# A change to a kernel

A Trainium2 kernel in Tile. Each change is traced through the code before it is run; then its result is given, and at the end why.

## The inputs

From the reference program:

~~~python
D_MODEL = 1024
BATCH = 1
SEQ = 256
DEPTH = 2
N_MIXERS = 2
A_CONFIGS = ((128, 1), (512, 4), (2048, 16))
A_GROUPS = len(A_CONFIGS)
A_HEADS = 16
A_HEAD_DIM = D_MODEL // A_HEADS
A_WIDTH = A_HEADS * A_HEAD_DIM
N_BUCKETS = 32
MAX_DISTANCE = 2048
B_HEADS = 4
B_DK = D_MODEL // 2 // B_HEADS
B_DV = D_MODEL // B_HEADS
B_QK = B_HEADS * B_DK
B_V = B_HEADS * B_DV
B_GATE_RANK = 16
B_TAU = 16.0
B_CHUNK = 64
B_IN = 2 * B_QK + B_V + B_GATE_RANK + B_V
D_FF = 2816
CONV_W = 3
EPS = 1e-6
NEG_INF = -1e30
N_A = (DEPTH + 1) // 2
N_B = DEPTH // 2
kernel_name = "hybrid_dilated_gla_convffn"
_drawn_inputs = setup_inputs
def setup_inputs(seed: int = 0) -> dict:
    key = jax.random.key(seed)
    ks = jax.random.split(key, 24)
    f32 = jnp.float32
    nrm = lambda k, shape, s: jax.random.normal(k, shape, f32) * s
    D = D_MODEL
    return {
        "x": nrm(ks[0], (BATCH, SEQ, D), 1.0),
        "c": nrm(ks[1], (BATCH, D), 1.0),
        "w_in_a": nrm(ks[2], (N_A, D, A_GROUPS * 3 * A_WIDTH), D ** -0.5),
        "w_out_a": nrm(ks[3], (N_A, A_WIDTH, D), A_WIDTH ** -0.5),
        "rel_bias": nrm(ks[4], (N_BUCKETS, A_GROUPS * A_HEADS), 0.5),
        "w_in_b": nrm(ks[5], (N_B, D, B_IN), D ** -0.5),
        "w_gate_b": nrm(ks[6], (N_B, B_GATE_RANK, B_QK), B_GATE_RANK ** -0.5),
        "b_gate_b": nrm(ks[7], (N_B, B_QK), 0.1),
        "gnorm_b": 1.0 + nrm(ks[8], (N_B, B_DV), 0.02),
        "w_out_b": nrm(ks[9], (N_B, B_V, D), B_V ** -0.5),
        "norm_mix": 1.0 + nrm(ks[10], (DEPTH, D), 0.02),
        "norm_ffn": 1.0 + nrm(ks[11], (DEPTH, D), 0.02),
        "w_ada": nrm(ks[12], (DEPTH, D, 6 * D), 0.5 * D ** -0.5),
        "b_ada": nrm(ks[13], (DEPTH, 6 * D), 0.02),
        "w_up": nrm(ks[14], (DEPTH, D, 2 * D_FF), D ** -0.5),
        "conv_w": nrm(ks[15], (DEPTH, CONV_W, 2 * D_FF), CONV_W ** -0.5),
        "conv_b": nrm(ks[16], (DEPTH, 2 * D_FF), 0.02),
        "w_down": nrm(ks[17], (DEPTH, D_FF, D), D_FF ** -0.5),
        "norm_final": 1.0 + nrm(ks[18], (D,), 0.02),
    }
def setup_inputs(seed=0):
    import zlib
    import numpy as np
    out = dict(_drawn_inputs(seed))
    spreads = {}
    factors = {'b_gate_b': 6.001,
     'gnorm_b': 8.0,
     'norm_mix': 6.756,
     'norm_ffn': 6.659,
     'conv_b': 6.834,
     'norm_final': 2.894}
    for name, (base, spread) in spreads.items():
        noise = np.random.default_rng([zlib.crc32(name.encode()), seed]).standard_normal(out[name].shape)
        drawn = base * np.exp(spread * noise) if base else spread * noise
        out[name] = __import__('jax').numpy.asarray(drawn.astype(out[name].dtype))
    for name, factor in factors.items():
        out[name] = (out[name] * factor).astype(out[name].dtype)
    return out
~~~

## The kernel

This version passes the check below.

~~~python
import math
from contextlib import ExitStack, contextmanager
import numpy as np
import concourse.bass as bass
import concourse.tile as tile
from concourse import mybir
from concourse.masks import make_identity
from concourse._compat import with_exitstack
F32 = mybir.dt.float32
EXP_LN = "natural_log_exp_and_others"
F32R = mybir.dt.float32r
U32 = mybir.dt.uint32
AF = mybir.ActivationFunctionType
ALU = mybir.AluOpType
P = 128
D = 1024
T = 256
KT = D // P
E = 64
NPAIR = 8
NG = 3
FF = 2816
NFF = FF // P
NH_B = 4
CH = 64
EPS = 1e-6
NEG = -1e30
CONFIGS = ((128, 1), (512, 4), (2048, 16))
N_BUCKETS = 32
MAX_DISTANCE = 2048
ROWS = ((0, 512), (2, 128), (1, 128))
NROW = 768
KEYS = T + 2 * CH
C_BADA = 0
C_NMIX = C_BADA + 96
C_NFFN = C_NMIX + 16
C_NFIN = C_NFFN + 16
C_BG = C_NFIN + 8
C_GN = C_BG + 4
C_CW = C_GN + 2
C_CB = C_CW + 2 * 3 * 44
C_END = C_CB + 2 * 44
ADA_ORDER = [x for kt in range(KT) for x in ((0, kt), (1, kt))]
ADA_ORDER += [(2, kt) for kt in range(KT)]
ADA_ORDER += [x for kt in range(KT) for x in ((3, kt), (4, kt))]
ADA_ORDER += [(5, kt) for kt in range(KT)]
@with_exitstack
def trunk(ctx: ExitStack, tc: tile.TileContext, I, out):
    nc = tc.nc
    PSUM = bass.MemoryType.PSUM
    const = ctx.enter_context(tc.tile_pool(name="const", bufs=1))
    state = ctx.enter_context(tc.tile_pool(name="state", bufs=1))
    wraw = ctx.enter_context(tc.tile_pool(name="wraw", bufs=4))
    wspl = ctx.enter_context(tc.tile_pool(name="wspl", bufs=3))
    tmp = ctx.enter_context(tc.tile_pool(name="tmp", bufs=3))
    psum = ctx.enter_context(tc.tile_pool(name="psum", bufs=2, space=PSUM))
    dram = ctx.enter_context(tc.tile_pool(name="dram", bufs=1, space=bass.MemoryType.DRAM))
    cycle = iter("pstpstst" * 1000)
    def bank(name="ps", tag=None):
        tag = tag or next(cycle)
        return psum.tile([P, 512], F32, tag=tag, name=name, bufs={"p": 2, "s": 3, "t": 3}[tag])
    mm = nc.tensor.matmul
    def exp_ln_after(last):
        with tc.issue_after(last.ins):
            nc.scalar.preload_act_table_set(EXP_LN)
    c_row = wspl.tile([P, 2048], F32, tag="whi", name="c_row")
    nc.sync.dma_start(c_row[:1, :D], I["c"])
    x_all = state.tile([P, KT, T], F32, name="x_all")
    x = [x_all[:, kt, :] for kt in range(KT)]
    for i in range(2):
        nc.sync.dma_start(x_all[:, 4 * i : 4 * i + 4, :], I["xT"][:, 4 * i : 4 * i + 4, :])
    small = const.tile([P, C_END], F32, name="small")
    nc.sync.dma_start(small[:, :C_CW], I["small"][:, :C_CW])
    def col(at):
        return small[:, at : at + 1]
    ones_d = const.tile([P, P], F32, name="ones_d")
    nc.vector.memset(ones_d, 1.0 / D)
    eps = const.tile([P, 1], F32, name="eps")
    nc.vector.memset(eps, EPS)
    ident = const.tile([P, P], F32, name="ident")
    make_identity(nc, ident)
    c_bc = const.tile([P, D], F32, name="c_bc")
    for n in range(2):
        ps = bank("cb", "t")
        mm(ps, ones_d[:1, :], c_row[:1, 512 * n : 512 * n + 512], start=True, stop=True)
        silu = nc.scalar.activation(c_bc[:, 512 * n : 512 * n + 512], ps, AF.Silu, scale=float(D))
    exp_ln_after(silu)
    mod = {}
    def ada_chunk(l, n, engines="vv"):
        raw = wraw.tile([P, 2048], F32, tag="raw", name="ada_raw")
        nc.sync.dma_start(raw, I["w_ada"][l, n])
        for s in range(2):
            piece, kt = ADA_ORDER[2 * n + s]
            dot = tmp.tile([P, 1], F32, tag="dot", name="dot", bufs=4)
            w = raw[:, D * s : D * s + D]
            if engines[s] == "v":
                nc.vector.tensor_tensor_reduce(
                    w, w, c_bc, op0=ALU.mult, op1=ALU.add, scale=1.0, scalar=0.0, accum_out=dot,
                )
            else:
                nc.gpsimd.tensor_tensor(w, w, c_bc, op=ALU.mult)
                nc.scalar.activation(w, w, AF.Identity, accum_out=dot)
            m = state.tile([P, 1], F32, tag=f"mod{l}{piece}{kt}", name="mod")
            b = col(C_BADA + 48 * l + 8 * piece + kt)
            if piece in (1, 4):
                g = col((C_NMIX if piece == 1 else C_NFFN) + 8 * l + kt)
                sc = tmp.tile([P, 1], F32, tag="sc", name="sc", bufs=4)
                nc.vector.tensor_scalar(sc, dot, b, 1.0, op0=ALU.add, op1=ALU.add)
                nc.vector.tensor_tensor(m, sc, g, op=ALU.mult)
            else:
                nc.vector.tensor_tensor(m, dot, b, op=ALU.add)
            mod[l, piece, kt] = m
    last_load = [None]
    def split(src, n, dmas=1):
        raw = wraw.tile([P, 2048], F32, tag="raw", name="raw")
        for i in range(dmas):
            c = slice(n * i // dmas, n * (i + 1) // dmas)
            last_load[0] = nc.sync.dma_start(raw[:, c], src[:, c])
        hi = wspl.tile([P, 2048], F32R, tag="whi", name="whi")
        lo = wspl.tile([P, 2048], F32R, tag="wlo", name="wlo")
        for i in range(0, n, n // 2):
            c = slice(i, i + n // 2)
            nc.scalar.copy(hi[:, c], raw[:, c])
        for i in range(0, n, n // 2):
            c = slice(i, i + n // 2)
            nc.vector.tensor_tensor(lo[:, c], raw[:, c], hi[:, c].bitcast(F32), op=ALU.subtract)
        return hi, lo
    def mm3(ps, a, b, start, stop):
        mm(ps, a[0], b[0], start=start, stop=False)
        mm(ps, a[0], b[1], start=False, stop=False)
        return mm(ps, a[1], b[0], start=False, stop=stop)
    def hpart(name, dt, n=KT):
        return [state.tile([P, T], dt, tag=f"{name}{k}", name=name) for k in range(n)]
    norm_ops = []
    def rstd_of(squares, n=D, tag=None):
        ps = bank("ms", tag)
        for i, sq in enumerate(squares):
            a = mm(ps[:, :T], ones_d, sq, start=(i == 0), stop=(i == len(squares) - 1))
        ln = tmp.tile([P, T], F32, tag="ln", name="ln", bufs=2)
        nc.scalar.activation(ln, ps[:, :T], AF.Ln, bias=eps[:, 0:1], scale=D / n)
        r = tmp.tile([P, T], F32, tag="rstd", name="rstd", bufs=2)
        norm_ops[:] = a, nc.scalar.activation(r, ln, AF.Exp, scale=-0.5)
        return r
    sums = {}
    def add_square(kt):
        sq = tmp.tile([P, T], F32, tag="sq", name="sq")
        i = nc.scalar.activation(sq, x[kt], AF.Square)
        part = 0 if kt < 3 else 1 if kt < 7 else 2
        if kt in (0, 3, 7):
            sums[part] = sq
        else:
            acc = tmp.tile([P, T], F32, tag="sqacc", name="sqacc")
            (nc.gpsimd if kt < 3 else nc.vector).tensor_tensor(acc, sums[part], sq, op=ALU.add)
            sums[part] = acc
        if kt < 6:
            squared[0] = i
    def shift(pool, columns):
        pad = pool.tile([P, columns], F32, tag=f"pad{len(pads)}", name="pad")
        pads.append(pad)
    pads = []
    shift(state, 16)
    h_hi, h_lo = hpart("hhi", F32R), hpart("hlo", F32R)
    shift(state, 16)
    def by_residue(ap):
        return ap.rearrange("p (i r) -> p r i", r=4)
    def in_order(ap):
        return ap.rearrange("p (r i) -> p i r", r=4)
    def grouped(ap):
        return ap.rearrange("p (r i) -> p r i", r=4)
    def as_tokens(ap):
        return ap.rearrange("p (i r) -> p i r", r=4)
    chain = {}
    squared = [None, None]
    @contextmanager
    def behind(*those):
        with ExitStack() as st:
            for i in those:
                st.enter_context(tc.issue_after(i.ins))
            yield
    def normed(l, sub, r, kt):
        xr = tmp.tile([P, T], F32, tag="xr", name="xr")
        a, sh = mod[l, 3 * sub + 1, kt], mod[l, 3 * sub, kt]
        nc.vector.scalar_tensor_tensor(xr, x[kt], a[:, 0:1], r, op0=ALU.mult, op1=ALU.mult)
        src, hi, lo = xr[:, :], h_hi[kt][:, :], h_lo[kt][:, :]
        if (l, sub) == (0, 0):
            src, hi, lo = by_residue(src), grouped(hi), grouped(lo)
        i = nc.scalar.activation(hi, src, AF.Identity, bias=sh[:, 0:1])
        j = nc.vector.scalar_tensor_tensor(
            lo, src, sh[:, 0:1], hi.bitcast(F32), op0=ALU.add, op1=ALU.subtract
        )
        chain[kt] = chain[7] = i, j
        return h_hi[kt], h_lo[kt]
    def keep_warm(n):
        ps = bank("warm")
        for i in range(n):
            mm(ps[:, :P], ones_d, ones_d, start=True, stop=True)
    def all_normed(l, sub):
        r = rstd_of([sums[0], sums[1], sums[2]])
        with behind(norm_ops[0]):
            keep_warm(6)
        return [normed(l, sub, r, kt) for kt in range(KT)]
    def residual(l, sub, kt, ps):
        g = mod[l, 3 * sub + 2, kt]
        i = nc.vector.scalar_tensor_tensor(x[kt], ps, g[:, 0:1], x[kt], op0=ALU.mult, op1=ALU.add)
        if kt < 6:
            squared[1] = i
    def parts(w, at, n=P):
        return w[0][:, at : at + n], w[1][:, at : at + n]
    tab = const.tile([33, 48], F32, name="tab")
    nc.sync.dma_start(tab[:32, :], I["rel_bias"])
    nc.vector.memset(tab[32:33, :], 1.0)
    oh = wspl.tile([P, 2048], F32, tag="whi", name="oh")
    nc.sync.dma_start(oh[:33, :NROW], I["onehot"])
    rows_d = dram.tile([16, NROW], F32, name="rows_d")
    at_pool = tc.tile_pool(name="att", bufs=2)
    att = at_pool.__enter__()
    rows = att.tile([16, NROW], F32, tag="pt", name="rows")
    def load_bias(u):
        b = att.tile([P, KEYS + 3], F32, tag="bias", name="bias")
        r = rows_d[:, :]
        for hh in range(2):
            own, at = slice(CH * hh, CH * hh + CH), r.offset + (2 * u + hh) * NROW
            nc.sync.dma_start(b[own, 2 * CH :], bass.AP(r.tensor, at, [[4, CH], [1, T + 3]]))
            nc.sync.dma_start(b[own, 0 : 2 * CH].rearrange("p (g x) -> p g x", g=2),
                              bass.AP(r.tensor, at + 512, [[1, CH], [P, 2], [1, CH]]))
        return b[:, :]
    sq = wspl.tile([P, 2048], F32, tag="wlo", name="sq").rearrange("p (k t) -> p k t", k=KT)
    nc.vector.tensor_tensor(sq[:, 0:4, :], x_all[:, 0:4, :], x_all[:, 0:4, :], op=ALU.mult)
    nc.scalar.activation(sq[:, 4:8, :], x_all[:, 4:8, :], AF.Square)
    for n in (4, 2, 1):
        nc.vector.tensor_tensor(sq[:, 0:n, :], sq[:, 0:n, :], sq[:, n : 2 * n, :], op=ALU.add)
    r = rstd_of([sq[:, 0, :]])
    w0, h = [], []
    for kt in range(KT):
        ada_chunk(0, kt)
        h.append(normed(0, 0, r, kt))
        w0.append(split(I["w0"][kt], 15 * P, dmas=1 if kt else 2))
    with behind(*norm_ops):
        at = 0
        for g, n in ROWS:
            ps = bank("rows", "s")
            c = slice(at, at + n)
            mm(ps[:16, :n], tab[:, 16 * g : 16 * g + 16], oh[:33, c], start=True, stop=True)
            nc.scalar.copy(rows[:, c], ps[:16, :n])
            at += n
    with tc.issue_after(last_load[0].ins):
        nc.sync.dma_start(rows_d, rows)
        nc.sync.dma_start(small[:, C_CW:], I["small"][:, C_CW:])
    o_hi, o_lo = [], []
    rest = [(0, n) for n in range(8, 24)] + [(1, n) for n in range(24)]
    def next_ada():
        if rest:
            ada_chunk(*rest.pop(0))
    def attend(u, q, k, v, bias):
        m = tmp.tile([P, 16], F32, tag="m", name="m")
        prob = [att.tile([P, KEYS + 3], F32, tag="prob", name="prob", bufs=6) for _ in range(4)]
        pt = att.tile([P, 4, KEYS], F32, tag="pt", name="pt")
        heads = [slice(E * hh, E * hh + E) for hh in range(2)]
        def shared(s, r):
            n = T + r + r % 2
            for i, (a, b) in enumerate(((0, 0), (1, 0), (0, 1))):
                mm(s[:, 0:n], q[0][a][:, r].rearrange("p a b -> p (a b)"), k[0][b][:, 0:n], start=(i == 0), stop=(i == 2))
        def dilated(s, r):
            own = slice(CH * r, CH * r + CH)
            for g in (1, 2):
                at = T + r + CH * (g - 1)
                for e in heads:
                    mm(s[e, at : at + CH], q[g][e, own], k[g][e, own], start=True, stop=True)
        for h in range(2):
            s = [bank("s", "s") for _ in range(2)]
            shared(s[0], 2 * h)
            dilated(s[0], 2 * h)
            shared(s[1], 2 * h + 1)
            dilated(s[1], 2 * h + 1)
            for i in range(2):
                r = 2 * h + i
                back = bass.AP(bias.tensor, bias.offset + KEYS - 1 + r, [bias.ap[0], [-1, KEYS + r]])
                nc.vector.tensor_tensor_reduce(
                    prob[r][:, 0 : KEYS + r], s[i][:, 0 : KEYS + r], back,
                    op0=ALU.add, op1=ALU.max, scale=1.0, scalar=-3e38, accum_out=m[:, r : r + 1],
                )
        for h in range(2):
            rs = slice(2 * h, 2 * h + 2)
            nc.vector.tensor_scalar(m[:, 4:8][:, rs], m[:, 0:4][:, rs], -1.0, None, op0=ALU.mult)
            for r in (2 * h, 2 * h + 1):
                c = prob[r][:, 0 : KEYS + r]
                nc.scalar.activation(c, c, AF.Exp, bias=m[:, 4 + r : 5 + r], accum_out=m[:, 8 + r : 9 + r])
            nc.vector.reciprocal(m[:, 12:16][:, rs], m[:, 8:12][:, rs])
            for r in (2 * h, 2 * h + 1):
                f = m[:, 12 + r : 13 + r]
                pn = att.tile([P, KEYS], F32, tag="pn", name="pn", bufs=3)
                nc.vector.tensor_scalar(grouped(pn[:, 0:T]), by_residue(prob[r][:, 0:T]), f, None, op0=ALU.mult)
                nc.vector.tensor_scalar(pn[:, T:KEYS], prob[r][:, T + r : KEYS + r], f, None, op0=ALU.mult)
                t = bank("t", "t")
                for j in range(3):
                    c = slice(P * j, P * j + P)
                    nc.tensor.transpose(t[:, c], pn[:, c], ident)
                (nc.vector.tensor_copy if r % 2 else nc.scalar.copy)(pt[:, r, :], t[:, 0:KEYS])
        po = bank("po", "t")
        for n in range(2):
            for hh, e in enumerate(heads):
                mm(grouped(po[e, :T]), v[n][:, e], pt[:, :, P * n + E * hh : P * n + E * hh + E], start=(n == 0), stop=False)
        for r in range(4):
            for hh, e in enumerate(heads):
                at = P * (r % 2) + P + E * hh
                mm(po[e, CH * r : CH * r + CH], v[r // 2][:, at : at + E],
                   pt[:, r, T + E * hh : T + E * hh + E], start=False, stop=(r == 3))
        hi = att.tile([P, T], F32R, tag=f"ohi{u}", name="ohi", bufs=1)
        lo = att.tile([P, T], F32R, tag=f"olo{u}", name="olo", bufs=1)
        src, hv, lv = in_order(po[:, :T]), as_tokens(hi), as_tokens(lo)
        nc.scalar.copy(hv, src)
        nc.vector.tensor_tensor(lv, src, hv.bitcast(F32), op=ALU.subtract)
        o_hi.append(hi)
        o_lo.append(lo)
    def evacuate(q, k, g, pq, pk):
        if g:
            nc.scalar.mul(q[g], pq, 0.125)
            return nc.vector.tensor_copy(k[g], pk)
        qh, ql = q[0]
        for hh in range(2):
            own = slice(E * hh, E * hh + E)
            nc.scalar.mul(qh[own, :, hh, :], grouped(pq[own]), 0.125)
            nc.vector.scalar_tensor_tensor(ql[own, :, hh, :], grouped(pq[own]), 0.125, qh[own, :, hh, :].bitcast(F32),
                                           op0=ALU.mult, op1=ALU.subtract)
        pk = in_order(pk)
        kh, kl = (as_tokens(z[:, 0:T]) for z in k[0])
        nc.scalar.copy(kh, pk)
        return nc.vector.tensor_tensor(kl, pk, kh.bitcast(F32), op=ALU.subtract)
    def by_group(v, pv, n):
        copy = (nc.scalar.copy, nc.vector.tensor_copy)[n]
        top, low = slice(0, CH), slice(CH, P)
        copy(v[top, 0 : 2 * P], pv[top, 0 : 2 * P])
        copy(v[low, :].rearrange("p (g x) -> p g x", g=3)[:, ::2, :], pv[low, 0 : 3 * P].rearrange("p (g x) -> p g x", g=3)[:, ::2, :])
        nc.scalar.copy(v[low, P : 2 * P], pv[top, 2 * P : 3 * P])
        nc.scalar.copy(v[top, 2 * P : 3 * P], pv[low, P : 2 * P])
    q_pair = [[att.tile([P, 4, 2, CH], F32R, tag=f"q0{i}{j}", name="q", bufs=1) for j in range(2)] for i in range(2)]
    for z in q_pair[0] + q_pair[1]:
        nc.gpsimd.memset(z.bitcast(F32), 0.0)
    for u in range(NPAIR):
        with tc.issue_after(last_load[0].ins):
            bias = load_bias(u)
        q = [q_pair[u % 2]]
        k = [[att.tile([P, T + 4], F32R, tag=f"k0{i}", name="k") for i in range(2)]]
        for z in k[0]:
            nc.gpsimd.memset(z[:, T:].bitcast(F32), 0.0)
        for g in (1, 2):
            q.append(att.tile([P, T], F32, tag=f"q{g}", name="q"))
            k.append(att.tile([P, T], F32, tag=f"k{g}", name="k"))
        v = [att.tile([P, NG * P], F32, tag=f"v{t}", name="v") for t in range(2)]
        if u == 0:
            b0 = [bank("pqk", tg) for tg in "ssspp"]
            pqk = [b[:, T * i : T * i + T] for b in b0[:3] for i in range(2)]
            pv = b0[3:]
            b1 = [bank("pqk", "t") for _ in range(3)]
            pqk1 = [b[:, T * i : T * i + T] for b in b1 for i in range(2)]
            for kt in range(KT):
                s, e = kt == 0, kt == KT - 1
                for i in range(2 * NG):
                    mm3(pqk[i][:, :T], parts(w0[kt], P * i), h[kt], s and i % 2 == 0, e and i % 2 == 1)
                wv = parts(w0[kt], 6 * P, NG * P)
                for t in range(2):
                    ht = [y[:, P * t : P * t + P] for y in h[kt]]
                    mm3(pv[t][:, : NG * P], ht, wv, s, e)
                for i in range(2 * NG):
                    mm3(pqk1[i], parts(w0[kt], 9 * P + P * i), h[kt], s and i % 2 == 0, e and i % 2 == 1)
        if u < 2:
            for g in range(NG):
                evacuate(q, k, g, (pqk, pqk1)[u][2 * g], (pqk, pqk1)[u][2 * g + 1])
        else:
            for g in range(NG):
                w = split(I["wqk"][u - 2, g], 2048)
                pqk = bank("pqk", "p")
                pq, pk = pqk[:, :T], pqk[:, T:]
                for kt in range(KT):
                    s, e = kt == 0, kt == KT - 1
                    mm3(pq[:, :T], parts(w, 2 * P * kt), h[kt], s, False)
                    mm3(pk[:, :T], parts(w, 2 * P * kt + P), h[kt], False, e)
                with behind(evacuate(q, k, g, pq, pk)):
                    next_ada()
        if u > 0:
            pv = [bank("pv", "p") for _ in range(2)]
            for half in range(2):
                with behind(*chain[7]):
                    w = split(I["wv"][u - 1, half], 1536)
                for k4 in range(4):
                    kt = 4 * half + k4
                    wv = parts(w, 384 * k4, 384)
                    for t in range(2):
                        ht = [y[:, P * t : P * t + P] for y in h[kt]]
                        mm3(pv[t][:, :384], ht, wv, kt == 0, kt == KT - 1)
        for n in range(2):
            by_group(v[n], pv[n], n)
        attend(u, q, k, v, bias)
        if u == 1:
            for n in range(2):
                next_ada()
    o = list(zip(o_hi, o_lo))
    def project(src, o, l, sub):
        ends = []
        for n in range(4):
            w = split(src[n], 2048)
            ps = [bank("py", "ppst"[n])] * 2
            if n == 3:
                ps[1] = bank("py", "s")
            order = [(kt, i) for kt in range(KT) for i in range(2)]
            if n == 3:
                order.sort(key=lambda x: x[1])
            for kt, i in order:
                with behind(*(ends[n - 2 :][:1] if (n, kt) == (2, 2) else ())):
                    e = mm3(ps[i][:, T * i : T * i + T], parts(w, 2 * P * kt + P * i), o[kt],
                            kt == 0 and (n == 3 or i == 0), kt == KT - 1 and (n == 3 or i == 1))
            ends.append(e)
            for i in range(2):
                residual(l, sub, 2 * n + i, ps[i][:, T * i : T * i + T])
                add_square(2 * n + i)
    project(I["w_out_a"], o, 0, 0)
    at_pool.__exit__(None, None, None)
    def ffn(l):
        h = all_normed(l, 1)
        with tc.tile_pool(name=f"ffn{l}", bufs=2) as pool:
            g_hi = [pool.tile([P, T], F32R, tag=f"ghi{i}", name="ghi", bufs=1) for i in range(NFF)]
            g_lo = [pool.tile([P, T], F32R, tag=f"glo{i}", name="glo", bufs=1) for i in range(NFF)]
            for i in range(NFF):
                with behind(*(squared[:1], chain[3], chain[7])[min(i, 2)]):
                    w = split(I["w_up"][l, i], 2048)
                pab = bank("pab")
                pu = [pab[:, :T], pab[:, T:]]
                for kt in range(KT):
                    for s in range(2):
                        mm3(pu[s][:, :T], parts(w, 2 * P * kt + P * s), h[kt], kt == 0 and s == 0, kt == KT - 1 and s == 1)
                ab = []
                for s in range(2):
                    f = i + NFF * s
                    cw = [col(C_CW + 132 * l + 44 * j + f) for j in range(3)]
                    r = pool.tile([P, T], F32, tag=f"r{s}", name="r")
                    u = pu[s]
                    nc.scalar.activation(r, u[:, :T], AF.Identity, scale=cw[2], bias=col(C_CB + 44 * l + f))
                    nc.vector.scalar_tensor_tensor(r[:, 1:T], u[:, 0 : T - 1], cw[1], r[:, 1:T],
                                                   op0=ALU.mult, op1=ALU.add)
                    nc.vector.scalar_tensor_tensor(r[:, 2:T], u[:, 0 : T - 2], cw[0], r[:, 2:T],
                                                   op0=ALU.mult, op1=ALU.add)
                    ab.append(r)
                sa = pool.tile([P, T], F32, tag="sa", name="sa")
                silu = nc.scalar.activation(sa, ab[0], AF.Silu)
                g32 = pool.tile([P, T], F32, tag="g32", name="g32")
                nc.vector.tensor_tensor(g32, sa, ab[1], op=ALU.mult)
                nc.scalar.copy(g_hi[i], g32)
                nc.vector.tensor_tensor(g_lo[i], g32, g_hi[i].bitcast(F32), op=ALU.subtract)
                if i % (3, 5)[l] == 2 and i < 20:
                    with behind(*chain[7]):
                        next_ada()
            exp_ln_after(silu)
            for f2 in range(0, KT, 2):
                pd = [bank("pd") for _ in range(2)]
                for half, f in ((0, 0), (0, 1), (1, 0), (1, 1)):
                    w = split(I["w_down"][l, f2 + f, half], 11 * P)
                    for j in range(11):
                        i = 11 * half + j
                        mm3(pd[f][:, :T], parts(w, P * j), (g_hi[i], g_lo[i]), i == 0, i == NFF - 1)
                for f in range(2):
                    residual(l, 1, f2 + f, pd[f][:, :T])
                    add_square(f2 + f)
                    if l == 1 and f2 + f < KT - 1:
                        nc.scalar.mul(x[f2 + f], x[f2 + f], col(C_NFIN + f2 + f))
                    if l == 0 and f2 < 6:
                        next_ada()
    ffn(0)
    gl_pool = tc.tile_pool(name="gla", bufs=1)
    gla = gl_pool.__enter__()
    def gt(shape, name, dt=F32, bufs=1, tag=None):
        return gla.tile(shape, dt, tag=tag or name, name=name, bufs=bufs)
    nbg = gt([P, NH_B], "nbg")
    nc.vector.tensor_scalar(nbg, small[:, C_BG : C_BG + 4], -1.0, None, op0=ALU.mult)
    keep = gt([P, NH_B * T], "keep", tag="D")
    nc.gpsimd.memset(keep, 1.0)
    nc.gpsimd.memset(keep.rearrange("p (n c) -> p n c", c=CH)[:, :, 0:1], 0.0)
    h = all_normed(1, 0)
    causal = gt([P, 2, P], "causal")
    nc.sync.dma_start(causal, I["causal"])
    w_g = gt([16, 512], "w_g")
    nc.sync.dma_start(w_g, I["w_gate"])
    glr_copy = []
    def log_gates():
        with behind(*chain[5]):
            w_gl = split(I["w_glr"], 7 * 16 + P)
        ps = bank("glr", "t")
        for kt in range(KT):
            mm3(ps[:, :T], parts(w_gl, 16 * kt), h[kt], kt == 0, kt == KT - 1)
        glr = gt([16, T], "glr")
        glr_copy.append(nc.vector.tensor_copy(glr, ps[:16, :T]))
        nz = gt([P, NH_B * T], "nz", tag="A")
        for hd in range(NH_B):
            ps = bank("z", "sttt"[hd])
            mm(ps[:, :T], w_g[:, P * hd : P * hd + P], glr, start=True, stop=True)
            nc.scalar.activation(nz[:, T * hd : T * hd + T], ps[:, :T], AF.Identity,
                                 scale=-1.0, bias=nbg[:, hd : hd + 1])
        ea = gt([P, NH_B * T], "ea", tag="B")
        nc.scalar.activation(ea, nz, AF.Abs)
        nc.scalar.activation(ea, ea, AF.Exp, scale=-1.0)
        nc.scalar.activation(ea, ea, AF.Ln, bias=1.0)
        sp = gt([P, NH_B * T], "sp", tag="C")
        nc.vector.scalar_tensor_tensor(sp, nz, 0.0, ea, op0=ALU.max, op1=ALU.add)
        cs = gt([P, NH_B * T], "cs")
        nc.vector.tensor_tensor_scan(cs, keep, sp, 0.0, op0=ALU.mult, op1=ALU.add)
        cs3 = cs.rearrange("p (n c) -> p n c", c=CH)
        last = cs3[:, :, CH - 1 : CH]
        e_q, e_k, e_d = (gt([P, NH_B * T], n, tag=t) for n, t in (("e_q", "A"), ("e_k", "B"), ("e_d", "D")))
        nc.scalar.activation(e_q, cs, AF.Exp, scale=-1.0 / 16)
        nc.scalar.activation(e_k, cs, AF.Exp, scale=1.0 / 16)
        dl = gt([P, NH_B * T], "dl", tag="C")
        nc.vector.tensor_tensor(dl.rearrange("p (n c) -> p n c", c=CH), cs3,
                                last.to_broadcast([P, NH_B * 4, CH]), op=ALU.subtract)
        nc.scalar.activation(e_d, dl, AF.Exp, scale=1.0 / 16)
        dec = gt([P, NH_B * 4], "dec")
        nc.scalar.activation(dec, last.rearrange("p n c -> p (n c)"), AF.Exp, scale=-1.0 / 16)
        return e_q, e_k, e_d, dec
    pv = [[bank("pv", tg) for _ in range(2)] for tg in "ps"]
    for n in range(4):
        with behind(*(squared, chain[5], chain[7], glr_copy)[n]):
            w = split(I["w_v_b"][n], 2048)
            if n > 1:
                next_ada()
        for i in range(2):
            kt = 2 * n + i
            for t in range(2):
                ht = [y[:, P * t : P * t + P] for y in h[kt]]
                for s in range(2):
                    mm3(pv[t][s], ht, parts(w, D * i + 512 * s, 512), kt == 0, kt == KT - 1)
        if n == 1:
            e_q, e_k, e_d, dec = log_gates()
    v = [gt([P, D], f"v{t}") for t in range(2)]
    for t in range(2):
        nc.scalar.copy(v[t][:, 0:512], pv[t][0])
        nc.vector.tensor_copy(v[t][:, 512:D], pv[t][1])
    shift(gla, 8)
    o_n = []
    def states(hd):
        w = split(I["w_qk_b"][hd], 2048)
        pqk = bank("pqk", "p")
        pq, pk = pqk[:, :T], pqk[:, T:]
        for kt in range(KT):
            mm3(pq, parts(w, 2 * P * kt), h[kt], kt == 0, False)
            mm3(pk, parts(w, 2 * P * kt + P), h[kt], False, kt == KT - 1)
        c = slice(T * hd, T * hd + T)
        q_t, k_t, k_d = (gt([P, T], nm, bufs=2) for nm in ("q_t", "k_t", "k_d"))
        nc.vector.tensor_tensor(k_d, pk, e_d[:, c], op=ALU.mult)
        nc.vector.scalar_tensor_tensor(q_t, pq, P ** -0.5, e_q[:, c], op0=ALU.mult, op1=ALU.mult)
        nc.vector.tensor_tensor(k_t, pk, e_k[:, c], op=ALU.mult)
        ps = bank("kdt", "t")
        kd = gt([P, T], "kdT", bufs=2)
        for t in range(2):
            c = slice(P * t, P * t + P)
            nc.tensor.transpose(ps[:, c], k_d[:, c], ident)
        nc.scalar.copy(kd, ps[:, :T])
        pa = bank("a", "s")
        for t in range(2):
            c = slice(P * t, P * t + P)
            mm(pa[:, c], k_t[:, c], q_t[:, c], start=True, stop=True)
        a_t = gt([P, 2, P], "a_t", bufs=2)
        nc.gpsimd.memset(a_t, 0.0)
        nc.vector.copy_predicated(a_t, causal.bitcast(U32), pa[:, :T].rearrange("p (a b) -> p a b", a=2))
        vh = slice(T * hd, T * hd + T)
        st = []
        kv = bank("kv", "t")
        for n in range(3):
            t, r = n // 2, slice(CH * (n % 2), CH * (n % 2) + CH)
            d = (kv[:, :T], ps[:, T:], kv[:, T:])[n]
            mm(d, kd[r, P * t : P * t + P], v[t][r, vh], start=True, stop=True)
        for n in range(3):
            d = (kv[:, :T], ps[:, T:], kv[:, T:])[n]
            s = gt([P, T], f"st{n}", bufs=2)
            if n == 0:
                nc.scalar.copy(s, d)
            else:
                nc.vector.scalar_tensor_tensor(s, st[-1], dec[:, 4 * hd + n : 4 * hd + n + 1], d,
                                               op0=ALU.mult, op1=ALU.add)
            st.append(s)
        return q_t, a_t, st
    def output(hd, q_t, a_t, st):
        po = bank("o", "s")
        for et in range(2):
            ev = slice(T * hd + P * et, T * hd + P * et + P)
            for t in range(2):
                d = po[:, T * et + P * t : T * et + P * t + P]
                mm(d, v[t][:, ev], a_t[:, t, :], start=True, stop=False)
                for n in range(2 * t, 2 * t + 2):
                    if n:
                        mm(po[:, T * et + CH * n : T * et + CH * n + CH],
                           st[n - 1][:, P * et : P * et + P], q_t[:, CH * n : CH * n + CH],
                           start=False, stop=(n % 2 == 1))
        sq = gt([P, 2 * T], "osq", bufs=1)
        nc.scalar.activation(sq, po, AF.Square)
        acc = gt([P, T], "oacc", bufs=1)
        nc.vector.tensor_tensor(acc, sq[:, 0:T], sq[:, T : 2 * T], op=ALU.add)
        rr = rstd_of([acc], 256, "s")
        on = gt([P, 2, T], f"on{hd}")
        for et in range(2):
            nc.vector.scalar_tensor_tensor(on[:, et, :], po[:, T * et : T * et + T], col(C_GN + et), rr,
                                           op0=ALU.mult, op1=ALU.mult)
        o_n.append(on)
    r_g = []
    def gate(n):
        w = split(I["w_r_b"][n], 2048)
        pr = bank("pr", "p")
        for kt in range(KT):
            for s in range(2):
                mm3(pr[:, T * s : T * s + T], parts(w, 2 * P * kt + P * s), h[kt],
                    kt == 0 and s == 0, kt == KT - 1 and s == 1)
        if n % 2 == 0:
            r_g.append(gt([P, 4, T], "r4", tag=("C", "cs")[n // 2]))
        nc.scalar.copy(r_g[-1][:, 2 * (n % 2) : 2 * (n % 2) + 2, :], pr.rearrange("p (a b) -> p a b", a=2))
    s0 = states(0)
    s1 = states(1)
    output(0, *s0)
    s2 = states(2)
    output(1, *s1)
    s3 = states(3)
    output(2, *s2)
    gate(0)
    next_ada()
    output(3, *s3)
    for n in range(1, 4):
        gate(n)
        if n < 2:
            next_ada()
    o = []
    for n in range(4):
        r = r_g[n // 2][:, 2 * (n % 2) : 2 * (n % 2) + 2, :]
        with behind(*norm_ops):
            silu = nc.scalar.activation(r, r, AF.Silu)
        for et in range(2):
            i = 2 * n + et
            on = o_n[n][:, et, :]
            nc.vector.tensor_tensor(on, on, r[:, et, :], op=ALU.mult)
            hi, lo = gt([P, T], f"ohi{i}", F32R), gt([P, T], f"olo{i}", F32R)
            last_hi = nc.scalar.copy(hi, on)
            nc.vector.tensor_tensor(lo, on, hi.bitcast(F32), op=ALU.subtract)
            o.append((hi, lo))
    exp_ln_after(last_hi)
    project(I["w_out_b"], o, 1, 0)
    gl_pool.__exit__(None, None, None)
    ffn(1)
    r = rstd_of([sums[0], sums[1], sums[2]])
    for kt in range(2):
        nc.gpsimd.tensor_tensor(x[kt], x[kt], r, op=ALU.mult)
    for kt in range(2, KT - 1):
        nc.vector.tensor_tensor(x[kt], x[kt], r, op=ALU.mult)
    nc.vector.scalar_tensor_tensor(x[7], x[7], col(C_NFIN + 7), r, op0=ALU.mult, op1=ALU.mult)
    for eng, a, b in ((nc.sync, 2, 4), (nc.scalar, 0, 2), (nc.sync, 4, 6), (nc.sync, 6, 8)):
        eng.dma_start(out[a:b].rearrange("k p t -> p k t"), x_all[:, a:b, :])
def _bias_onehot():
    oh = np.zeros((33, NROW), np.float32)
    exact = N_BUCKETS // 2
    at = 0
    for g, size in ROWS:
        window, dilation = CONFIGS[g]
        dist = np.arange(512) - 255 if g == 0 else 4 * (np.arange(P) - 63)
        n = np.maximum(dist, exact).astype(np.float32)
        large = exact + (
            np.log(n / np.float32(exact)) / np.float32(math.log(MAX_DISTANCE / exact)) * np.float32(N_BUCKETS - exact)
        ).astype(np.int32)
        bucket = np.where(dist < exact, dist, np.minimum(large, N_BUCKETS - 1))
        ok = (dist >= 0) & (dist <= window) & (dist % dilation == 0) & (dist < T)
        for j in range(size):
            oh[bucket[j] if ok[j] else 32, at + j] = 1.0 if ok[j] else NEG
        at += size
    return oh
def _laid_out(a):
    A = {}
    def vec(v):
        return v.reshape(-1, P).T
    A["c"] = a["c"]
    A["small"] = np.concatenate(
        [vec(a[n]) for n in ("b_ada", "norm_mix", "norm_ffn", "norm_final", "b_gate_b", "gnorm_b", "conv_w", "conv_b")],
        axis=1,
    )
    A["xT"] = a["x"][0].T.reshape(KT, P, T).transpose(1, 0, 2)
    wa = a["w_ada"].reshape(2, D, 6, KT, P)
    wa = np.stack([wa[:, :, p, k, :] for p, k in ADA_ORDER], axis=1)
    A["w_ada"] = wa.reshape(2, 24, 2, D, P).transpose(0, 1, 4, 2, 3).reshape(2, 24, P, 2 * D)
    A["rel_bias"] = a["rel_bias"]
    A["onehot"] = _bias_onehot()
    w = a["w_in_a"][0].reshape(KT, P, NG, 3, NPAIR, P)
    qk = w[:, :, :, 0:2]
    A["w0"] = np.concatenate(
        [
            qk[:, :, :, :, 0].reshape(KT, P, 6 * P),
            w[:, :, :, 2, 0].reshape(KT, P, 3 * P),
            qk[:, :, :, :, 1].reshape(KT, P, 6 * P),
        ],
        axis=2,
    )
    A["wqk"] = qk[:, :, :, :, 2:].transpose(4, 2, 1, 0, 3, 5).reshape(6, NG, P, 2048)
    A["wv"] = w[:, :, :, 2, 1:].reshape(2, 4, P, NG, 7, P).transpose(4, 0, 2, 1, 3, 5).reshape(7, 2, P, 1536)
    def pairs(w):
        n = w.shape[1] // 256
        return w.reshape(KT, P, n, 256).transpose(2, 1, 0, 3).reshape(n, P, 2048)
    A["w_out_a"] = pairs(a["w_out_a"][0])
    A["w_out_b"] = pairs(a["w_out_b"][0])
    wu = a["w_up"].reshape(2, KT, P, 2, NFF, P)
    A["w_up"] = wu.transpose(0, 4, 2, 1, 3, 5).reshape(2, NFF, P, 2048)
    wd = a["w_down"].reshape(2, 2, 11, P, KT, P)
    A["w_down"] = wd.transpose(0, 4, 1, 3, 2, 5).reshape(2, KT, 2, P, 11 * P)
    wb = a["w_in_b"][0]
    A["w_qk_b"] = wb[:, 0:1024].reshape(KT, P, 2, NH_B, P).transpose(3, 1, 0, 2, 4).reshape(NH_B, P, 2048)
    A["w_v_b"] = wb[:, 1024:2048].reshape(4, 2, P, D).transpose(0, 2, 1, 3).reshape(4, P, 2 * D)
    A["w_glr"] = wb[:, 2048:2064].reshape(KT, P, 16).transpose(1, 0, 2).reshape(P, KT * 16)
    A["w_glr"] = np.pad(A["w_glr"], ((0, 0), (0, P - 16)))
    A["w_r_b"] = pairs(wb[:, 2064:])
    A["w_gate"] = a["w_gate_b"][0]
    s, t = np.arange(P)[:, None], np.arange(P)[None, :]
    A["causal"] = np.stack([(s // CH == t // CH) & (s <= t)] * 2, axis=1).astype(np.float32)
    return {k: np.ascontiguousarray(v) for k, v in A.items()}
def build(arrays):
    import concourse.bacc as bacc
    nc = bacc.Bacc("TRN2", target_bir_lowering=False, num_devices=1)
    I = {
        k: nc.dram_tensor(f"in_{k}", v.shape, mybir.dt.from_np(v.dtype), kind="ExternalInput").ap()
        for k, v in arrays.items()
    }
    out = nc.dram_tensor("out_y", (KT, P, T), F32, kind="ExternalOutput").ap()
    with tile.TileContext(nc, schedule_with_timeline_sim=True) as tc:
        trunk(tc, I, out)
    return nc
def kernel(**inputs):
    from concourse.bass_utils import run_bass_kernel_spmd
    arrays = _laid_out({k: np.asarray(v) for k, v in inputs.items()})
    nc = build(arrays)
    r = run_bass_kernel_spmd(nc, [{f"in_{k}": v for k, v in arrays.items()}], core_ids=[0])
    y = r.results[0]["out_y"]
    return np.ascontiguousarray(y.reshape(D, T).T.reshape(1, T, D))
~~~

## The check

Each version is built for the chip and then run in the instruction-level simulator with its race detector on. The run must end, and the outputs must be finite and agree with the reference within bounds. A version can fail by a data race, a semaphore race, a deadlock, NaN or inf, wrong values, a read of memory that it has not written, or a refusal by the build. The simulator fills memory that was never written with NaN and refuses most reads of bytes that still belong to an earlier tile. Tile gives a tile its slot at its first write; tiles of one tag take their slots in the order in which the code first writes them, while other ready work may be reordered; a deadlock over slots is found when the kernel is built.

## Change 1, to the kernel above

~~~diff
--- before.py
+++ after.py
@@ -130,7 +130,7 @@
         mm(ps, a[0], b[1], start=False, stop=False)
         return mm(ps, a[1], b[0], start=False, stop=stop)
     def hpart(name, dt, n=KT):
-        return [state.tile([P, T], dt, tag=f"{name}{k}", name=name) for k in range(n)]
+        return [state.tile([P, T + 32], dt, tag=f"{name}{k}", name=name) for k in range(n)]
     norm_ops = []
     def rstd_of(squares, n=D, tag=None):
         ps = bank("ms", tag)
@@ -181,7 +181,7 @@
         xr = tmp.tile([P, T], F32, tag="xr", name="xr")
         a, sh = mod[l, 3 * sub + 1, kt], mod[l, 3 * sub, kt]
         nc.vector.scalar_tensor_tensor(xr, x[kt], a[:, 0:1], r, op0=ALU.mult, op1=ALU.mult)
-        src, hi, lo = xr[:, :], h_hi[kt][:, :], h_lo[kt][:, :]
+        src, hi, lo = xr[:, :], h_hi[kt][:, 0:T], h_lo[kt][:, 0:T]
         if (l, sub) == (0, 0):
             src, hi, lo = by_residue(src), grouped(hi), grouped(lo)
         i = nc.scalar.activation(hi, src, AF.Identity, bias=sh[:, 0:1])
@@ -189,16 +189,46 @@
             lo, src, sh[:, 0:1], hi.bitcast(F32), op0=ALU.add, op1=ALU.subtract
         )
         chain[kt] = chain[7] = i, j
-        return h_hi[kt], h_lo[kt]
-    def keep_warm(n):
-        ps = bank("warm")
-        for i in range(n):
-            mm(ps[:, :P], ones_d, ones_d, start=True, stop=True)
-    def all_normed(l, sub):
+        return h_hi[kt][:, 0:T], h_lo[kt][:, 0:T]
+    TS = T + 2
+    for z in h_hi + h_lo:
+        nc.gpsimd.memset(z[:, T:].bitcast(F32), 0.0)
+    early, scaled = {}, {}
+    def shift_columns(l, sub):
+        for kt in range(KT):
+            hi, lo = (z[kt][:, T : T + 1] for z in (h_hi, h_lo))
+            nc.scalar.copy(hi, mod[l, 3 * sub, kt])
+            nc.vector.tensor_tensor(lo, mod[l, 3 * sub, kt], hi.bitcast(F32), op=ALU.subtract)
+    def scale(l, sub, kt):
+        a, hi, lo = mod[l, 3 * sub + 1, kt], h_hi[kt][:, 0:T], h_lo[kt][:, 0:T]
+        i = nc.scalar.activation(hi, x[kt], AF.Identity, scale=a[:, 0:1])
+        j = nc.vector.scalar_tensor_tensor(lo, x[kt], a[:, 0:1], hi.bitcast(F32), op0=ALU.mult, op1=ALU.subtract)
+        scaled[kt] = i, j
+    def load_early(kt, first, second):
+        if kt == 5:
+            with behind(*scaled[3]):
+                early[0] = split(first, 2048)
+        if kt == 6:
+            with behind(*scaled[6]):
+                early[1] = split(second, 2048)
+    def all_normed(l, sub, tag):
+        ps = [bank("early", tag) for _ in range(2)]
+        def products(tiles):
+            for kt in tiles:
+                for s in range(2):
+                    mm3(ps[s][:, 0:TS], parts(early[0], 2 * P * kt + P * s), (h_hi[kt][:, 0:TS], h_lo[kt][:, 0:TS]),
+                        kt == 0, kt == KT - 1)
+        products(range(2))
         r = rstd_of([sums[0], sums[1], sums[2]])
         with behind(norm_ops[0]):
-            keep_warm(6)
-        return [normed(l, sub, r, kt) for kt in range(KT)]
+            products(range(2, KT))
+        def whole(s, out):
+            dot = tmp.tile([P, 1], F32, tag="dot", name="dot", bufs=4)
+            nc.scalar.copy(dot, ps[s][:, T : T + 1])
+            nc.vector.tensor_tensor(out, ps[s][:, 0:T], r, op=ALU.mult)
+            nc.scalar.activation(out, out, AF.Identity, bias=dot[:, 0:1])
+            return out
+        return [normed(l, sub, r, kt) for kt in range(KT)], whole
     def residual(l, sub, kt, ps):
         g = mod[l, 3 * sub + 2, kt]
         i = nc.vector.scalar_tensor_tensor(x[kt], ps, g[:, 0:1], x[kt], op0=ALU.mult, op1=ALU.add)
@@ -397,6 +427,7 @@
     o = list(zip(o_hi, o_lo))
     def project(src, o, l, sub):
         ends = []
+        shift_columns(l, 1)
         for n in range(4):
             w = split(src[n], 2048)
             ps = [bank("py", "ppst"[n])] * 2
@@ -410,22 +441,33 @@
                     e = mm3(ps[i][:, T * i : T * i + T], parts(w, 2 * P * kt + P * i), o[kt],
                             kt == 0 and (n == 3 or i == 0), kt == KT - 1 and (n == 3 or i == 1))
             ends.append(e)
+            if n == 3:
+                load_early(5, I["w_up"][l, 0], I["w_up"][l, 1])
             for i in range(2):
                 residual(l, sub, 2 * n + i, ps[i][:, T * i : T * i + T])
                 add_square(2 * n + i)
+                scale(l, 1, 2 * n + i)
+                if n == 3:
+                    load_early(6 + i, I["w_up"][l, 0], I["w_up"][l, 1])
     project(I["w_out_a"], o, 0, 0)
     at_pool.__exit__(None, None, None)
     def ffn(l):
-        h = all_normed(l, 1)
+        h, whole = all_normed(l, 1, "p")
         with tc.tile_pool(name=f"ffn{l}", bufs=2) as pool:
             g_hi = [pool.tile([P, T], F32R, tag=f"ghi{i}", name="ghi", bufs=1) for i in range(NFF)]
             g_lo = [pool.tile([P, T], F32R, tag=f"glo{i}", name="glo", bufs=1) for i in range(NFF)]
             for i in range(NFF):
-                with behind(*(squared[:1], chain[3], chain[7])[min(i, 2)]):
-                    w = split(I["w_up"][l, i], 2048)
-                pab = bank("pab")
-                pu = [pab[:, :T], pab[:, T:]]
-                for kt in range(KT):
+                w = early.get(i)
+                if i > 1:
+                    with behind(*chain[7]):
+                        w = split(I["w_up"][l, i], 2048)
+                if i == 0:
+                    with behind(*chain[7]):
+                        pu = [whole(s, pool.tile([P, T], F32, tag="u", name="u")) for s in range(2)]
+                else:
+                    pab = bank("pab")
+                    pu = [pab[:, :T], pab[:, T:]]
+                for kt in range(KT if i else 0):
                     for s in range(2):
                         mm3(pu[s][:, :T], parts(w, 2 * P * kt + P * s), h[kt], kt == 0 and s == 0, kt == KT - 1 and s == 1)
                 ab = []
@@ -450,6 +492,8 @@
                     with behind(*chain[7]):
                         next_ada()
             exp_ln_after(silu)
+            if l == 0:
+                shift_columns(1, 0)
             for f2 in range(0, KT, 2):
                 pd = [bank("pd") for _ in range(2)]
                 for half, f in ((0, 0), (0, 1), (1, 0), (1, 1)):
@@ -457,13 +501,19 @@
                     for j in range(11):
                         i = 11 * half + j
                         mm3(pd[f][:, :T], parts(w, P * j), (g_hi[i], g_lo[i]), i == 0, i == NFF - 1)
+                if (l, f2) == (0, 6):
+                    load_early(5, I["w_r_b"][0], I["w_v_b"][0])
                 for f in range(2):
                     residual(l, 1, f2 + f, pd[f][:, :T])
                     add_square(f2 + f)
                     if l == 1 and f2 + f < KT - 1:
                         nc.scalar.mul(x[f2 + f], x[f2 + f], col(C_NFIN + f2 + f))
-                    if l == 0 and f2 < 6:
-                        next_ada()
+                    if l == 0:
+                        scale(1, 0, f2 + f)
+                        if f2 < 6:
+                            next_ada()
+                        else:
+                            load_early(f2 + f, I["w_r_b"][0], I["w_v_b"][0])
     ffn(0)
     gl_pool = tc.tile_pool(name="gla", bufs=1)
     gla = gl_pool.__enter__()
@@ -474,7 +524,7 @@
     keep = gt([P, NH_B * T], "keep", tag="D")
     nc.gpsimd.memset(keep, 1.0)
     nc.gpsimd.memset(keep.rearrange("p (n c) -> p n c", c=CH)[:, :, 0:1], 0.0)
-    h = all_normed(1, 0)
+    h, whole = all_normed(1, 0, "t")
     causal = gt([P, 2, P], "causal")
     nc.sync.dma_start(causal, I["causal"])
     w_g = gt([16, 512], "w_g")
@@ -516,10 +566,17 @@
         return e_q, e_k, e_d, dec
     pv = [[bank("pv", tg) for _ in range(2)] for tg in "ps"]
     for n in range(4):
-        with behind(*(squared, chain[5], chain[7], glr_copy)[n]):
-            w = split(I["w_v_b"][n], 2048)
-            if n > 1:
-                next_ada()
+        if n == 0:
+            w = early[1]
+            with behind(*chain[7]):
+                r_g = [gt([P, 2, T], "r2")]
+                for s in range(2):
+                    whole(s, r_g[0][:, s, :])
+        else:
+            with behind(*((), chain[5], chain[7], glr_copy)[n]):
+                w = split(I["w_v_b"][n], 2048)
+                if n > 1:
+                    next_ada()
         for i in range(2):
             kt = 2 * n + i
             for t in range(2):
@@ -598,7 +655,6 @@
             nc.vector.scalar_tensor_tensor(on[:, et, :], po[:, T * et : T * et + T], col(C_GN + et), rr,
                                            op0=ALU.mult, op1=ALU.mult)
         o_n.append(on)
-    r_g = []
     def gate(n):
         w = split(I["w_r_b"][n], 2048)
         pr = bank("pr", "p")
@@ -606,9 +662,10 @@
             for s in range(2):
                 mm3(pr[:, T * s : T * s + T], parts(w, 2 * P * kt + P * s), h[kt],
                     kt == 0 and s == 0, kt == KT - 1 and s == 1)
-        if n % 2 == 0:
-            r_g.append(gt([P, 4, T], "r4", tag=("C", "cs")[n // 2]))
-        nc.scalar.copy(r_g[-1][:, 2 * (n % 2) : 2 * (n % 2) + 2, :], pr.rearrange("p (a b) -> p a b", a=2))
+        if n < 3:
+            r4 = gt([P, 4, T], "r4", tag=("C", "cs")[n - 1])
+            r_g[n:] = [r4[:, 2 * i : 2 * i + 2, :] for i in range(2)]
+        nc.scalar.copy(r_g[n], pr.rearrange("p (a b) -> p a b", a=2))
     s0 = states(0)
     s1 = states(1)
     output(0, *s0)
@@ -616,16 +673,16 @@
     output(1, *s1)
     s3 = states(3)
     output(2, *s2)
-    gate(0)
+    gate(1)
     next_ada()
     output(3, *s3)
-    for n in range(1, 4):
+    for n in range(2, 4):
         gate(n)
-        if n < 2:
+        if n < 3:
             next_ada()
     o = []
     for n in range(4):
-        r = r_g[n // 2][:, 2 * (n % 2) : 2 * (n % 2) + 2, :]
+        r = r_g[n]
         with behind(*norm_ops):
             silu = nc.scalar.activation(r, r, AF.Silu)
         for et in range(2):
~~~

### Trace

1. The hunks, in order.
   - `hpart`: h tiles grow from `[P, T]` to `[P, T + 32]`, 16 tiles, 128 bytes more each per partition.
   - `normed`: slices `0:T`.
   - `keep_warm` is removed. `shift_columns`, `scale`, `load_early`, a new `all_normed` with two banks of a passed tag, and `whole` are added.
   - `project`: `shift_columns(l, 1)`, `scale`, early loads of `w_up[l, 0]` and `w_up[l, 1]`.
   - `ffn`: tag `"p"`, i = 0 through `whole` (tag `u`), no `pab` bank at i = 0. The down loop scales for `(1, 0)`.
   - Mixer b: tag `"t"`, `w_v_b[0]` from `early[1]`, tile `r2` for gate 0, and gates 1 to 3 renumbered.

2. h tiles. `nc.gpsimd.memset(z[:, T:].bitcast(F32), 0.0)` covers columns 256 to 287. `shift_columns` writes column 256, `scale` writes 0:256, and the product reads 0:258. Column 257 is therefore a written zero, and nothing is read unwritten. GpSimd touches only SBUF here.

3. Is the algebra right? The bank holds Wᵀ(a·x) in 0:T and Wᵀ·shift in column T. `whole` multiplies 0:T by `r` and adds column T as the bias. That equals Wᵀ(a·x·r + sh). The values agree apart from rounding.

4. Do the mod entries exist in time? The queue `rest` has 40 chunks.
   - Attention takes 2 at u = 1 and 3 for each of six u: 20. Layer 0 is finished and layer 1 has chunks 0 to 3, so `shift_columns(0, 1)` has its pieces.
   - `ffn(0)` takes i = 2, 5, 8, 11, 14, 17: 6 more, so layer 1 has 0 to 9. `shift_columns(1, 0)` and `scale(1, 0, kt)` need 0 to 7, which are present.
   - The down loop adds 6 (to 15), the v loop 2, and the gates 2 (to 19). `shift_columns(1, 1)` needs chunks 12 to 19, all present. No lookup fails.

5. Weight slots. The last `project` weight, `early[0]` and `early[1]` fill the three `whi` slots. The next split is i = 2, and it takes the slot of the finished `project` weight. `behind(*scaled[3])` and `behind(*scaled[6])` name operations already created at those calls. In the down loop, `load_early(5, ...)` comes at f2 = 6, with kt 0 to 5 scaled, and `load_early(6, ...)` follows `scale(1, 0, 6)`. No cycle arises.

6. Gates. `gate(1)` makes `r4` in tag `C` and sets `r_g[1:]` to two halves. `gate(2)` makes the `cs` tile and replaces `r_g[2:]`. `gate(3)` writes `r_g[3]`. `r_g[0]` comes from `w_r_b[0]` through `early[0]`. The indices agree.

7. Space, in bytes per partition, with small tiles rounded to 32.
   - const: 1984 + 512 + 32 + 512 + 4096 + 192 = 7328.
   - state: 8192 + 16·1152 + 96·32 + 128 = 29824.
   - wraw 32768 and wspl 49152.
   - tmp: 128 + 128 + 2048 + 2048 + 3·3072 + 192 = 13760.
   - Base: 132832.
   - gla: tags A, B, C, D, cs 20480; v 8192; q_t, k_t, k_d 6144; kdT 2048; a_t 2048; st 6144; osq 2048; oacc 1024; on 8192; ohi and olo 16384; causal 1024; w_g 2048; glr 1024; r2 2048; nbg, dec and pad 128. Sum 78976.
   - Total 211808. The Trainium skill's page on SBUF leaves about 208 KiB, so about 1,000 bytes remain.
   - att: q0 8192, k0 4224, q and k 8192, v 6144, bias about 3100, pt 12288, prob about 9300, pn 4608, o 16384, about 72400 in all. Total about 205200, which fits.
   - The ffn pool, with 2048 more for `u`, is about 55 KiB and fits.

8. PSUM tags. `bufs={"p": 2, "s": 3, "t": 3}`. The new `all_normed` takes two banks of its tag. `products(range(2))` writes both, and then `rstd_of` runs with tag None, so its bank comes from `next(cycle)`. The early banks are read last by `whole`, whose `nc.vector.tensor_tensor(out, ps[s][:, 0:T], r, ...)` needs `r`. Does the cycle ever give the `ms` bank tag `p` while both `p` banks are early ones? The cycle is `"pstpstst"`, and only untagged calls advance it: `ms` without a tag, `pab` and `pd`.

9. The count of untagged calls:
   - First `rstd_of([sq[:, 0, :]])`: index 0, `p`; nothing early is live.
   - `ffn(0)` `ms`: index 1, `s`. The early banks hold `p`, so this one proceeds.
   - `pab` for i = 1 to 21: 21 calls, indices 2 to 22. Index 2 is `t`. Index 3 is `p`, at i = 2, after `whole` frees the banks.
   - `pd`, 4 × 2 calls: indices 23 to 30.
   - `all_normed(1, 0, "t")` `ms`: index 31, 31 mod 8 = 7, `t`. Two early banks plus this one make 3 of 3. The last `pd` of tag `t` (index 29) is freed by `residual`, which does not wait on `ms`. It proceeds.
   - Mixer b: `pv`, `glr`, `z`, `pqk`, `kdt`, `a`, `kv`, `o` and `pr` all carry tags, and `rstd_of([acc], 256, "s")` carries `s`. `py` in `project` is tagged. `keep_warm`, which used to draw one, is gone.
   - `ffn(1)` `ms`: index 32, 32 mod 8 = 0, tag `p`.

10. Following index 32. `all_normed(1, 1, "p")` takes both `p` slots with `mm3(ps[s][:, 0:TS], ...)` for kt = 0, s = 0 and 1. These first writes stand before the `ms` matmul in the code, and tiles of one tag get slots in that order. The `ms` tile then needs a third `p` slot. A slot frees only after `whole` has read an early bank, `whole` needs `r`, and `r` needs `ms`. The remaining products also stand behind `norm_ops[0]`, the `ms` matmul. The cycle is closed and does not depend on the schedule.

11. Could another `p` user change this? Before it, `py` n = 0 and 1 hold `p` and are released by their residuals, so the early banks do get both slots. `"p": 2` allows no third. The finding stands.

12. Remaining places. The ISA-side operands are ordinary: `ps[s][:, T : T + 1]` is read by ScalarE from PSUM, VectorE has one PSUM input in `whole`, and 258 fp32 columns fit one 2 KiB bank. Each early group has its own bank with one start, so no group clears another's bits. `normed` rewrites h after the products, an ordering that Tile tracks.

13. Weighing. Space is tight, but by the sum it fits. Algebra, mod entries and gates close. The slot wait in `ffn(1)` is certain, and it is found over slots when the kernel is built, before any run. The forecast is a deadlock.

Verdict before the run: it deadlocks (chance of passing: 4 in 100).

### Result

The version deadlocked.

~~~text
DeadlockException: Deadlock detected!
Tile ms_7654 (needed by I-7655, InstMatmult from kernel.py::138) is waiting for a slot of tag 'p' of pool 'psum' (bufs=2); all of that tag's slots are held by early_7640, early_7641.
Tile raw_8087 (needed by I-8088, InstDMACopy from kernel.py::118) is waiting for a slot of tag 'raw' (without tag= or offset=, a tile's tag is its name) of pool 'wraw' (bufs=4); all of that tag's slots are held by ada_raw_7935, raw_7864, raw_7945, raw_8016.
If the tiles on a line above must be live at the same time, raise bufs= for their tag or give some of them another tag.
  line 785, in kernel: nc = build(arrays)
  line 779, in build: with tile.TileContext(nc, schedule_with_timeline_sim=True) as tc:
~~~

## Trying a fix

Steps 9 and 10 found it: `ms_7654` is the index 32 draw, tag 'p', and `early_7640` and `early_7641` are the two products that fill `bufs=2`. The `raw_8087` wait follows. The repair tried keeps `ms` off the early banks' tag.

~~~diff
--- before.py
+++ after.py
@@ -220,5 +220,5 @@
                         kt == 0, kt == KT - 1)
         products(range(2))
-        r = rstd_of([sums[0], sums[1], sums[2]])
+        r = rstd_of([sums[0], sums[1], sums[2]], tag="s")
         with behind(norm_ops[0]):
             products(range(2, KT))
~~~

All three calls now put `ms` in `s`, whose three slots hold no early bank. The cycle shifts: `ffn(0)` draws indices 1 to 29, `ffn(1)` 30 to 58, the last norm 59. Each `pd` pair still gets differing tags. In mixer b, `pv` and `z` need three `s` slots after `ms` is read. Space is unchanged; a race or wrong value behind the deadlock remains the main risk, a small one. Chance of passing: 85 in 100.

The patched version passed the check.

The run confirms that the build closes with `ms` in `s`, that the `raw_8087` wait goes with it, and that the values hold in the simulator; the patched version was not run on a chip. The patch cures the fault and keeps the whole change. It gives up the rotation of `ms` in `all_normed`. Another tag was one repair and not the only one: by the slot rule, an `ms` tile first written before the early banks would take its slot first and be freed by its own `Ln`. The last `rstd_of` stays untagged and holds up no early bank, so nothing else needs mending.

## Why change 1 failed

Live tiles of one tag cannot exceed its `bufs`, and a tile that waits for a slot deadlocks when its holders are released only through its own result. The rule comes from the message and from the way Tile hands out slots at first writes. Before the change, `all_normed` held no bank that waited for the result of its `rstd_of`, so any tag that the cycle drew there was harmless.

On a chip. The build stops while the instructions are being ordered, so no program exists and nothing reaches a chip.

The trace in hindsight. Steps 8 to 10 decided it, and they hold: 1 + 1 + 21 + 8 + 1 = 32 earlier draws, and 32 mod 8 = 0, tag `p`. Step 9's clearance of index 31 is consistent with the message, whose only wait for a PSUM slot is the later one on `p`. The space sum of step 7 recounts to 132832 + 78976 = 211808 bytes. The patched version leaves those sizes, the algebra of step 3 and the gates of step 6 alone, so its pass supports them as far as the check goes.

To carry over. When a change holds tiles across a call that takes a further tile, find the tag of that tile at every call, by counting the draws where the tags rotate, and check that a slot of that tag is free or is released without that call's result.
